# A change to a kernel

A Trainium2 kernel in raw Bass for eight cores. Each change is traced through the code before it is run; then its result is given, and at the end why.

## The inputs

From the reference program:

~~~python
D_MODEL = 1024
BATCH = 8
SEQ = 2048
DEPTH = 4
DEC_BATCH = 128
DEC_SEQ = 4
PAST_LEN = 16384
D_MIX = D_MODEL
D_POOL = D_MIX // 4
POOL_WINDOWS = (2, 4, 8, 16)
POOL_GROUPS = len(POOL_WINDOWS)
POOL_GC = D_POOL // POOL_GROUPS
POOL_PAST = max(POOL_WINDOWS) - 1
D_SCONV = (D_MIX - D_POOL) // 2
D_CCONV = D_MIX - D_POOL - D_SCONV
SCONV_K = 3
CCONV_K = 31
FFN_K = 3
D_FF = ((8 * D_MODEL // 3 + 127) // 128) * 128
D_IN = D_POOL + 3 * D_SCONV + 2 * D_CCONV
EPS = 1e-6
def setup_inputs(seed: int = 0) -> dict:
    key = jax.random.key(seed)
    ks = iter(jax.random.split(key, 32))
    def nrm(shape, s):
        return jax.random.normal(next(ks), shape, jnp.float32) * s
    return {
        "x_prompt": nrm((BATCH, SEQ, D_MODEL), 1.0),
        "x_sample": nrm((DEC_BATCH, DEC_SEQ, D_MODEL), 1.0),
        "c_prompt": nrm((BATCH, D_MODEL), 1.0),
        "c_sample": nrm((DEC_BATCH, D_MODEL), 1.0),
        "state_pool": nrm((DEPTH, DEC_BATCH, POOL_PAST, D_POOL), 1.0),
        "state_sconv": nrm((DEPTH, DEC_BATCH, SCONV_K - 1, D_SCONV), 1.0),
        "state_cconv": nrm((DEPTH, DEC_BATCH, CCONV_K - 1, D_CCONV), 0.5),
        "state_ffn": nrm((DEPTH, DEC_BATCH, FFN_K - 1, 2 * D_FF), 1.0),
        "w_ada": nrm((DEPTH, D_MODEL, 6 * D_MODEL), 0.5 * D_MODEL ** -0.5),
        "b_ada": nrm((DEPTH, 6 * D_MODEL), 0.01),
        "g_mix_pre": 1.0 + nrm((DEPTH, D_MODEL), 0.05),
        "g_mix_post": 1.0 + nrm((DEPTH, D_MODEL), 0.05),
        "g_ffn_pre": 1.0 + nrm((DEPTH, D_MODEL), 0.05),
        "g_ffn_post": 1.0 + nrm((DEPTH, D_MODEL), 0.05),
        "w_in": nrm((DEPTH, D_MODEL, D_IN), D_MODEL ** -0.5),
        "pool_w": nrm((DEPTH, POOL_GROUPS, POOL_GC, POOL_GC), POOL_GC ** -0.5),
        "pool_scale": 1.0 + nrm((DEPTH, D_POOL), 0.1),
        "sconv_w": nrm((DEPTH, SCONV_K, D_SCONV), SCONV_K ** -0.5),
        "cconv_w": nrm((DEPTH, CCONV_K, D_CCONV), CCONV_K ** -0.5),
        "cconv_b": nrm((DEPTH, D_CCONV), 0.01),
        "cln_g": 1.0 + nrm((DEPTH, D_CCONV), 0.05),
        "cln_b": nrm((DEPTH, D_CCONV), 0.01),
        "w_out": nrm((DEPTH, D_MIX, D_MODEL), D_MIX ** -0.5),
        "w_up": nrm((DEPTH, D_MODEL, 2 * D_FF), D_MODEL ** -0.5),
        "ffn_conv_w": nrm((DEPTH, FFN_K, 2 * D_FF), FFN_K ** -0.5),
        "w_down": nrm((DEPTH, D_FF, D_MODEL), D_FF ** -0.5),
    }
~~~

## The kernel

This version passes the check below. Parts that the changes do not touch are left out, as marked.

~~~python
import itertools
import numpy as np
import concourse.bass as bass
import concourse.mybir as mybir
from concourse.bass_utils import run_bass_kernel_spmd
F32 = mybir.dt.float32
BF16 = mybir.dt.bfloat16
AF = mybir.ActivationFunctionType
ALU = mybir.AluOpType
NCORES = 8
D = 1024
KC = 8
DEPTH = 4
SEQ = 2048
NS = 64
DP, DS, DC, DFF = 256, 384, 384, 2816
DIN = 2176
NFC = 44
NPAIR = 22
EPS = 1e-6
NPC = 512
NPIECE = SEQ // NPC
NCOL = NPC + NS
HP, HS, HC, HF = 15, 2, 30, 2
RPW = NPC + 28
OT_P, OT_S = 0, 2 * (HP + NS)
OT_C = OT_S + 3 * (HS + 32)
OT_F = OT_C + 3 * (HC + NS)
NOT = OT_F + NFC * (HF + 32)
PO = {}
_o = 0
for _n, _r in (("b_ada", 48), ("g_mix_pre", 8), ("g_mix_post", 8), ("g_ffn_pre", 8), ("g_ffn_post", 8),
               ("pool_scale", 2), ("sconv_w", 9), ("cconv_b", 3), ("cln_g", 3),
               ("cln_b", 3), ("ffn_conv_w", 132)):
    PO[_n] = _o
    _o += _r
# ... lines 37 to 43 stand in the diff
    return ("p", "s") if q == NPIECE - 1 else ("p",)
def ncols(seg):
    return NPC if seg == "p" else NS
class Done:
    def __init__(self, nc, name, known, step=1):
        self.sem, self.name, self.step, self.known = nc.alloc_semaphore(name), name, step, known
        self.value, self.made = 0, {}
    def inc(self, key):
        self.value += self.step
        self.made[key] = self.value
        return self.sem
    def at(self, key):
        if self.known is None:
            return self.made.get(key, self.step)
        return self.known[self.name][key]
class Queue:
    def __init__(self, engine):
        self.engine, self.past = engine, {}
    def wait_ge(self, done, key):
        v = done.at(key)
        if self.past.get(done.name, 0) < v:
            self.engine.wait_ge(done.sem, v)
            self.past[done.name] = v
class Banks:
    def __init__(self, banks):
        self.banks, self.last, self.of = list(banks), {}, {}
    def take(self, g):
        i = self.banks.pop(0)
        self.banks.append(i)
        before = self.last.get(i)
        self.last[i] = g
        return i, before
    def leave(self, i):
        self.banks.remove(i)
        return self.last[i]
def program(nc, known):
    def din(name, shape):
        return nc.dram_tensor(name, list(shape), F32, kind="ExternalInput").ap()
    def dout(name, shape):
        return nc.dram_tensor(name, list(shape), F32, kind="ExternalOutput").ap()
    xp_d = din("xp", [NPIECE, 128, KC * NPC])
    xs_d = din("xs", [128, KC * NS])
    cc_d = din("cc", [128, KC * 17])
    stp_d = din("st_pool", [DEPTH, 128, 2 * 16 * HP])
    sts_d = din("st_sconv", [DEPTH, 128, 3 * 16 * HS])
    stc_d = din("st_cconv", [DEPTH, 128, 3 * 16 * (HC + 4)])
    stf_d = din("st_ffn", [DEPTH, 128, NFC * 16 * HF])
    wada_d = din("w_ada", [DEPTH, 16, 128, KC * 384])
    pt_d = din("ptab", [128, DEPTH * NPT])
    cw_d = din("cconv_cw", [DEPTH, 128, 96 * 32])
    win_d = {name: din(f"w_in_{name}", [DEPTH, 128, KC * n]) for name, c0, n in WIN_PARTS}
    pw_d = din("pool_w", [2, 64, DEPTH * 2 * 64])
    wout_d = din("w_out", [DEPTH, KC, 128, KC * 128])
    wup_d = din("w_up", [DEPTH, NPAIR, 2, 128, KC * 128])
    wdn_d = din("w_down", [DEPTH, KC, 128, NPAIR * 128])
    gl_d = nc.dram_tensor("gated_rows", [3, 128, HC + NPC], BF16).ap()
    gls_d = nc.dram_tensor("gated_rows_s", [3, 128, 16 * (HC + 4)], BF16).ap()
    yp_d = dout("yp", [NPIECE, 128, KC * NPC])
    ys_d = dout("ys", [128, KC * NS])
# ... lines 103 to 109 stand in the diff
    def alloc(words):
        lo = top[0]
        top[0] += words
        assert top[0] <= nwords, top[0]
        return lo
    def at(lo, words, dt=F32):
        ap = arena[:, lo:lo + words]
        return ap if dt == F32 else ap.bitcast(dt)
    def new(words, dt=F32):
        return at(alloc(words), words, dt)
    def chunks(lo, n, dt):
        full = at(lo, n * (NCOL if dt == F32 else NCOL // 2), dt).rearrange("p (c n) -> p c n", c=n)
        return {"full": full, "p": [full[:, c, 0:NPC] for c in range(n)], "s": [full[:, c, NPC:NCOL] for c in range(n)],
                "sall": full[:, :, NPC:NCOL]}
    def prompt_chunks(n):
        full = new(n * NPC).rearrange("p (c n) -> p c n", c=n)
        return {"full": full, "p": [full[:, c, :] for c in range(n)]}
    X = [prompt_chunks(KC), chunks(alloc(KC * NCOL), KC, F32)]
    hm_lo = alloc(KC * NCOL // 2)
    hf_lo = alloc(KC * NCOL // 2)
    H = [chunks(hm_lo, KC, BF16), chunks(hf_lo, KC, BF16)]
    CAT = chunks(hf_lo, KC, BF16)
    AA = chunks(alloc(NPAIR * NCOL // 2), NPAIR, BF16)
    WR_lo = [alloc(WSLOT) for _ in range(NWS)]
    PT = new(DEPTH * NPT).rearrange("p (l n) -> p l n", l=DEPTH)
    DVA = [new(6 * KC * 17).rearrange("p (w c s) -> p w c s", w=6, c=KC) for _ in range(DEPTH)]
    ones_b = new(64, BF16)
    ones_f = new(128)
    invcnt = new(30).rearrange("p (c t) -> p c t", c=2)
    PW = new(DEPTH * 2 * 64, BF16).rearrange("p (l c n) -> p l c n", l=DEPTH, c=2)
    RS = [{"p": new(NPC)} for _ in range(2)]
    RS[1]["s"] = new(NS)
    SQ = new(NSQ * NPC // 2, BF16).rearrange("p (c n) -> p c n", c=NSQ)
    tn_lo = alloc(4 * NPC)
    TN = [at(tn_lo + i * NPC, NPC) for i in range(4)]
    TN2 = [at(tn_lo + i * 2 * NPC, 2 * NPC).rearrange("p (c n) -> p c n", c=2) for i in range(2)]
    HOT = new(16)
    HALO_P = [new(2 * HP).rearrange("p (c n) -> p c n", c=2) for _ in range(DEPTH)]
    HALO_S = [new(3 * HS).rearrange("p (c n) -> p c n", c=3) for _ in range(DEPTH)]
    HALO_C = [new(3 * HC // 2, BF16).rearrange("p (c n) -> p c n", c=3) for _ in range(DEPTH)]
# ... lines 150 to 192 left out
    for i in range(NACC):
        if i == 2:
            for _ in range(NUPB):
# ... lines 196 to 205 left out
    FF = chunks(ff_lo, KC, F32)
# ... lines 207 to 235 left out
    wh_in = [[Done(nc, f"wh_in{i}_{g}", known, 16) for g in range(2)] for i in range(NWS)]
    dones = [*gl_out, *gls_out, *rp_in, *rps_in, pe_done, act_done, dve_done, pt_in, cc_in, xs_in, *x_in[0], *x_in[1], *y_out, ys_out, stp_in, sts_in, stc_in, stf_in,
             *ot_out.values(), copied, pw_in, cw_in, *w_in,
             *[h for s in wh_in for h in s]]
    pe, act, dve, pool, sp = Queue(nc.tensor), Queue(nc.scalar), Queue(nc.vector), Queue(nc.gpsimd), Queue(nc.sync)
    wplan = []
    def plan_mod(l, blk):
        wplan.append((("ada", l, blk), wada_d[l, blk], KC, 384, ("mod", l, blk)))
    ada_at = {}
    def place(l, *places):
        for b, at_ in enumerate(places):
            ada_at.setdefault(at_, []).append((l, b))
    place(0, *[("start",)] * 6, *[("mix", -1)] * 2, *[("turn", -1)] * 6, ("up", 0, 0), ("up", 0, 1))
    place(1, *[("up", 0, j) for j in (3, 7, 11, 15, 19)], *[("mix", 0)] * 3, ("down", 0, 0), ("down", 0, 1),
          *[("up", 1, j) for j in (0, 2, 4, 6, 8, 10)])
    for l in (2, 3):
        t0 = 2 * l - 3
        place(l, ("up", t0, 14), ("up", t0, 18), *[("mix", t0)] * 2, ("down", t0, 0), ("down", t0, 1),
              *[("up", t0 + 1, j) for j in (3, 8, 13, 18)], ("mix", t0 + 1), ("down", t0 + 1, 0),
              *[("up", t0 + 2, j) for j in (0, 3, 6, 9)])
    def ada(*at_):
        return ada_at.get(at_, [])
    def unit(t):
        return UNITS[t] if 0 <= t < len(UNITS) else None
    def plan_down(u, mos):
        for mo in mos:
            wplan.append((("wd", *u, mo), wdn_d[u[0], mo], NPAIR, 128, ("o1", *u, mo, segs_of(u[1])[-1])))
    for b in ada("start"):
        plan_mod(*b)
    for t in range(-1, len(UNITS)):
        F, M = unit(t), unit(t + 1)
        if F:
            for j in range(NPAIR):
                wplan.append((("wu", *F, j), wup_d[F[0], j], KC, 256, ("u", *F, j, 1, segs_of(F[1])[-1])))
                for b in ada("up", t, j):
                    plan_mod(*b)
        if M:
            seg = segs_of(M[1])[-1]
            for name, c0, n in WIN_PARTS:
                wplan.append(((name, *M), win_d[name][M[0]], KC, n, (name, *M, n // 128 - 1, seg)))
# ... lines 276 to 282 stand in the diff
            for mo in range(KC):
                wplan.append((("wo", *M, mo), wout_d[M[0], mo], KC, 128, ("o0", *M, mo, seg)))
# ... lines 285 to 291 stand in the diff
    windex = {e[0]: i for i, e in enumerate(wplan)}
    def wview(key):
        i = windex[key]
        nk, n = wplan[i][2], wplan[i][3]
        return at(WR_lo[i % NWS], nk * n // 2, BF16).rearrange("p (k c) -> p k c", k=nk)
    def whalf(key, g):
        return at(WR_lo[windex[key] % NWS] + g * 512, 512, BF16).rearrange("p (k c) -> p k c", k=KC)
    norm_before = {}
    for stream in range(2):
        order = [(*u, which) for u in UNITS if u[1] % 2 == stream for which in ("pre0", "post0", "pre1", "post1")]
        norm_before.update(zip(order[1:], order))
    sq_order = []
    def squares_of(n, ks):
        if n:
            sq_order.extend((n, "p", k) for k in ks)
            if ks[-1] == KC - 1 and "s" in segs_of(n[1]):
                sq_order.extend([(n, "s", 0), None])
    for t in range(-1, len(UNITS)):
# ... lines 310 to 321 stand in the diff
            return SQ[:, sq_index[(n, seg, k)] % NSQ, :]
        return SQ[:, sq_index[(n, seg, 0)] % NSQ, k * NS:(k + 1) * NS]
    FREED_BY = {"mod": dve_done, "hb": act_done, "cg": dve_done, "bg": dve_done, "gb": act_done, "ga": dve_done, "up": act_done,
                "cv": act_done, "pm": act_done,  "ln1": dve_done, "ln2": dve_done, "o0": act_done, "o1": act_done, "u": act_done}
    def pe_program():
        def take(g):
            i, before = ring.take(g)
            ring.of[g] = bank[i]
            if before is not None:
                pe.wait_ge(FREED_BY[before[0]], ("free", before))
            return ring.of[g]
        def wait_weights(key):
            pe.wait_ge(w_in[windex[key] % NWS], key)
        def group(g, seg, nk, lhs, rhs, before=None):
            out = take(g)
            for k in range(nk):
                if before:
                    before(k)
                ins = nc.tensor.matmul(out[:, 0:ncols(seg)], lhsT=lhs(k), rhs=rhs(k), start=(k == 0), stop=(k == nk - 1))
            ins.then_inc(pe_done.inc(g), 1)
        def stat(n, k):
            pe.wait_ge(act_done, ("sq", n, "p", k))
            if k == 0 and n in norm_before:
                pe.wait_ge(act_done, ("ln", norm_before[n], "p"))
            nc.tensor.matmul(STAT[n[1] % 2]["p"], lhsT=ones_b, rhs=sq_buf(n, "p", k), start=(k == 0), stop=(k == KC - 1)
                             ).then_inc(pe_done.inc(("st", n, "p", k)), 1)
        def stat_s(n):
            if "s" not in segs_of(n[1]):
                return
            pe.wait_ge(act_done, ("sq", n, "s", 0))
            if "s" in segs_of(norm_before[n][1]):
                pe.wait_ge(act_done, ("ln", norm_before[n], "s"))
            else:
                before = ring.leave(6)
                pe.wait_ge(FREED_BY[before[0]], ("free", before))
            for k in range(KC):
                ins = nc.tensor.matmul(STAT[1]["s"], lhsT=ones_b, rhs=sq_buf(n, "s", k), start=(k == 0), stop=(k == KC - 1))
            ins.then_inc(pe_done.inc(("st", n, "s", 0)), 1)
        def mod_block(l, blk):
            wait_weights(("ada", l, blk))
# ... lines 362 to 368 left out
        def row(wname, sub, u, mo, nk, src, inside=None):
            wait_weights((wname, *u, mo))
            wv = wview((wname, *u, mo))
            for seg in segs_of(u[1]):
                group((f"o{sub}", *u, mo, seg), seg, nk, lambda k: wv[:, k, :], lambda k: src[seg][k], inside if seg == "p" else None)
# ... lines 374 to 379 left out
            return before
        def up_proj(t, F, M, P):
            l, q = F
            for j in range(NPAIR):
                for gv in range(2):
                    pe.wait_ge(wh_in[windex[("wu", l, q, j)] % NWS][gv], ("wu", l, q, j))
                    wv = whalf(("wu", l, q, j), gv)
                    for seg in segs_of(q):
                        before = h_ready(F, 1, seg) if j == 0 and gv == 0 else None
                        if P and seg == "p" and j == 0 and gv == 1:
                            before = lambda k: stat((*P, "post1"), 6) if k == 4 else None
                        if P and seg == "p" and j == 1 and gv == 0:
                            before = lambda k: stat((*P, "post1"), 7) if k == 0 else None
                        group(("u", l, q, j, gv, seg), seg, KC, lambda k: wv[:, k, :], lambda k: H[1][seg][k], before)
                if P and j == 1:
                    stat_s((*P, "post1"))
                if M and 7 <= j < 11:
                    stat((*M, "pre0"), 2 * (j - 7))
                    stat((*M, "pre0"), 2 * (j - 7) + 1)
                if M and j == 11:
                    stat_s((*M, "pre0"))
                for b in ada("up", t, j):
                    mod_block(*b)
        def mix_in(t, M):
            l, q = M
            segs = segs_of(q)
            def project(name, c, first=False):
                wait_weights((name, l, q))
                wv = wview((name, l, q))
                for seg in segs:
                    group((name, l, q, c, seg), seg, KC, lambda k: wv[:, k, c * 128:(c + 1) * 128], lambda k: H[0][seg][k],
                          h_ready(M, 0, seg) if first else None)
            for c in range(3):
                project("gb", c, first=(c == 0))
                project("ga", c)
            for ch in range(2):
                project("up", ch)
            for c in range(3):
                project("hb", c)
                project("cg", c)
# ... lines 420 to 425 stand in the diff
                    if seg == "p":
                        pe.wait_ge(rp_in[c], ("rp", l, q, c))
                    else:
                        pe.wait_ge(rps_in[c % 2], ("rps", l, c))
                    out = take(("cv", l, q, c, seg))
                    for i in range(8):
                        for g in range(4):
                            if seg == "p":
                                rhs = RP[c][:, g, 4 * i:4 * i + NPC]
                            else:
                                rhs = RPS[c % 2][:, g].rearrange("p (b j) -> p b j", j=HC + 4)[:, :, 4 * i:4 * i + 4]
                            ins = nc.tensor.matmul(out[32 * g:32 * g + 32, 0:ncols(seg)], lhsT=CW[:, (c * 4 + g) * 8 + i, :], rhs=rhs,
                                                   start=(i == 0), stop=(i == 7))
                    ins.then_inc(pe_done.inc(("cv", l, q, c, seg)), 1)
            for ch in range(2):
                pe.wait_ge(pw_in, ("pw", 1))
                for seg in segs:
                    pe.wait_ge(dve_done, ("pls", l, q, ch, seg))
                    group(("pm", l, q, ch, seg), seg, 1, lambda k: PW[:, l, ch, :],
                          lambda k: PLS[ch][:, 0:NPC] if seg == "p" else PLS[ch][:, NPC:NCOL])
        def layer_sums(M):
            l, q = M
            for seg in segs_of(q):
                o, n = (0, NPC) if seg == "p" else (NPC, NS)
                pe.wait_ge(dve_done, ("vs", l, q, 2, seg))
                group(("ln1", l, q, seg), seg, 1, lambda k: ones_f, lambda k: VS[:, o:o + n])
                pe.wait_ge(dve_done, ("vqs", l, q, 2, seg))
                group(("ln2", l, q, seg), seg, 1, lambda k: ones_f, lambda k: VQS[:, o:o + n])
        def mix_out(M, F):
            n = (*M, "post0")
            for seg in segs_of(M[1]):
                for c in range(2):
                    pe.wait_ge(act_done, ("cat", *M, c, seg))
                for c in range(2, 5):
                    pe.wait_ge(dve_done, ("cat", *M, c, seg))
                for c in range(5, 8):
                    pe.wait_ge(act_done, ("cat", *M, c, seg))
# ... lines 463 to 469 stand in the diff
            post1 = (*F, "post1") if F else None
            post0, pre1 = [(*M, which) if M else None for which in ("post0", "pre1")]
            if F:
# ... lines 473 to 518 stand in the diff
                stat_s(post1)
            elif M:
                stat(post0, KC - 1)
                stat_s(post0)
                for c in range(KC):
                    stat(pre1, c)
                stat_s(pre1)
                for b in ada("turn", t):
                    mod_block(*b)
        pe.wait_ge(dve_done, ("ones",))
        for b in ada("start"):
            mod_block(*b)
        for c in range(KC):
            stat((*UNITS[0], "pre0"), c)
        for t in range(-1, len(UNITS)):
            beside(t, unit(t), unit(t + 1), unit(t - 1))
    def act_program():
        def run(out, in_, func, **kw):
            return nc.scalar.activation(out=out, in_=in_, func=func, **kw)
        warmed = itertools.count()
        def warm(func):
            i = next(warmed) % 16
            run(HOT[:, i:i + 1], ones_f[:, 0:1], func)
        def square_free(n, seg, k):
            i = sq_index[(n, seg, k)]
            for key in sq_order[max(i - NSQ, 0):max(i - NSQ + 1, 0)]:
                if key:
                    act.wait_ge(pe_done, ("st", *key))
        def square_two(n, k):
            l, q, which = n
            x = X[q % 2]["full"]
            if l == 0 and which == "pre0":
                act.wait_ge(x_in[q % 2][k], ("x", q, k))
                act.wait_ge(x_in[q % 2][k + 1], ("x", q, k + 1))
            elif which == "pre0":
                act.wait_ge(dve_done, ("x", l - 1, q, 1, k + 1))
            else:
                act.wait_ge(dve_done, ("x", l, q, 0, k + 1))
            square_free(n, "p", k + 1)
            i = sq_index[(n, "p", k)] % NSQ
            run(SQ[:, i:i + 2, :], x[:, k:k + 2, 0:NPC], AF.Square).then_inc(act_done.inc(("sq", n, "p", k + 1)), 1)
            act_done.made[("sq", n, "p", k)] = act_done.value
        def square_samples(n, src):
# ... lines 562 to 571 left out
            i = sq_index[(n, "s", 0)] % NSQ
            run(SQ[:, i, :].rearrange("p (k n) -> p k n", k=KC), src["sall"], AF.Square).then_inc(act_done.inc(("sq", n, "s", 0)), 1)
        def root(n):
            for seg in segs_of(n[1]):
                act.wait_ge(pe_done, ("st", n, seg, KC - 1 if seg == "p" else 0))
                rs = RS[n[1] % 2][seg]
                if n in norm_before and seg in segs_of(norm_before[n][1]):
                    act.wait_ge(dve_done, ("rs_read", norm_before[n], seg))
                run(rs, STAT[n[1] % 2][seg], AF.Ln, bias=float(D * EPS)).then_inc(act_done.inc(("ln", n, seg)), 1)
            for seg in segs_of(n[1]):
                rs = RS[n[1] % 2][seg]
                act.wait_ge(act_done, ("ln", n, seg))
                run(rs, rs, AF.Exp, scale=-0.5).then_inc(act_done.inc(("rs", n, seg)), 1)
# ... lines 585 to 590 left out
        def row(u, sub, mo, dst):
            l, q = u
            n = (l, q, f"post{sub}")
            g = (f"o{sub}", l, q, mo, "p")
            act.wait_ge(pe_done, g)
            run(dst["p"][mo], ring.of[g], AF.Identity, scale=dvc(l, 3 * sub + 2, mo)).then_inc(act_done.inc(("y", n, mo, "p")), 1)
            square_free(n, "p", mo)
            run(sq_buf(n, "p", mo), ring.of[g], AF.Square).then_inc(act_done.inc(("sq", n, "p", mo)), 1)
            act_done.made[("free", g)] = act_done.value
            if "s" in segs_of(q):
                g = (f"o{sub}", l, q, mo, "s")
                act.wait_ge(pe_done, g)
                run(dst["s"][mo], ring.of[g][:, 0:NS], AF.Copy).then_inc(act_done.inc(("y", n, mo, "s")), 1)
                act_done.made[("free", g)] = act_done.value
                if mo == KC - 1:
                    square_samples(n, dst)
        def up_proj(F, M, P):
            l, q = F
            segs, first, last = segs_of(q), q == 0, q == NPIECE - 1
            def silu(j):
                nn = NCOL if "s" in segs else NPC
                gate = ACC[j % NACC][:, 0, 0:nn]
                act.wait_ge(dve_done, ("tap", l, q, 2 * j, segs[-1]))
                run(gate, gate, AF.Silu).then_inc(act_done.inc(("silu", l, q, j)), 1)
            for j in range(NPAIR):
                U, Us = UPB[j % NUPB]
                if j >= NUPB:
                    act.wait_ge(dve_done, ("tap", l, q, 2 * (j - NUPB) + 1, segs[-1]))
                if j >= NACC:
                    act.wait_ge(dve_done, ("a", l, q, j - NACC))
# ... lines 621 to 632 left out
                for gv in range(2):
                    i, ci = 2 * j + gv, j + gv * NPAIR
                    acc = ACC[j % NACC][:, gv]
# ... lines 636 to 656 left out
                if not last:
                    act.wait_ge(act_done, ("uc", l, q, 2 * j + 1))
                    run(HALO_F[l][:, j], U[:, :, NPC:NPC + HF], AF.Copy).then_inc(act_done.inc(("halo_j", l, q, j)), 1)
                    if j == NPAIR - 1:
                        act_done.made[("halo_f", l, q)] = act_done.value
                if P and j == 1:
                    root((*P, "post1"))
# ... lines 664 to 667 left out
                if M and j == 8 and "s" in segs_of(M[1]):
                    square_samples((*M, "pre0"), X[1])
                if M and j == 11:
                    root((*M, "pre0"))
                if M and 14 <= j < 18:
                    operand(M, 0, (2 * (j - 14), 2 * (j - 14) + 1))
            silu(NPAIR - 1)
        def mix_in(M, F):
            l, q = M
            segs = segs_of(q)
            def gate(name, i, c, func, scale=1.0):
                if i >= 2:
                    act.wait_ge(dve_done, ("gate_read", l, q, i - 2, segs[-1]))
                elif F:
                    act.wait_ge(dve_done, ("a", *F, NPAIR - 3))
                for seg in segs:
# ... lines 684 to 686 left out
                    run(dst, ring.of[g][:, 0:ncols(seg)], func, scale=scale).then_inc(act_done.inc(("free", g)), 1)
            for c in range(3):
                gate("gb", c, c, AF.Tanh, 0.5)
            for ch in range(2):
                if ch:
                    act.wait_ge(dve_done, ("up_read", l, q, 0))
                elif F:
                    act.wait_ge(dve_done, ("a", *F, NPAIR - 1))
                for seg in segs:
                    g = ("up", l, q, ch, seg)
                    act.wait_ge(pe_done, g)
                    if seg == "p":
                        run(UPx[0][:, HP:HP + NPC], ring.of[g], AF.Copy).then_inc(act_done.inc(("free", g)), 1)
                    else:
                        run(UPx[1][:, :, HP:HP + 4], by4(ring.of[g][:, 0:NS]), AF.Copy).then_inc(act_done.inc(("free", g)), 1)
            def first_tap(c):
                Z, Zs = ZB[c % 2]
                if c == 2:
                    act.wait_ge(dve_done, ("cat", l, q, 2, segs[-1]))
                for seg in segs:
                    act.wait_ge(dve_done, ("z" if seg == "p" else "zs", l, q, c))
                    dst = CA[c % 2][:, 0:NPC] if seg == "p" else by4(CA[c % 2][:, NPC:NCOL])
                    run(dst, Z[:, 0:NPC] if seg == "p" else Zs[:, :, 0:4], AF.Identity, scale=pcol(l, "sconv_w", c)
                        ).then_inc(act_done.inc(("ca0", l, q, c, seg)), 1)
                if not last:
                    run(HALO_S[l][:, c, :], Z[:, NPC:NPC + HS], AF.Copy).then_inc(act_done.inc(("halo_s", l, q, c)), 1)
            last = q == NPIECE - 1
            for c in range(3):
                gate("hb", 3 + c, c, AF.Copy)
                if c:
                    first_tap(c - 1)
            first_tap(2)
            act.wait_ge(dve_done, ("cat", l, q, 4, segs[-1]))
            for c in range(3):
                for seg in segs:
                    g = ("cv", l, q, c, seg)
                    o, n = (0, NPC) if seg == "p" else (NPC, NS)
                    act.wait_ge(pe_done, g)
                    run(VB[:, c, o:o + n], ring.of[g][:, 0:n], AF.Identity, scale=0.5, bias=pcol(l, "cconv_b", c)
                        ).then_inc(act_done.inc(("vb", l, q, c, seg)), 1)
                    act_done.made[("free", g)] = act_done.value
                    act.wait_ge(act_done, ("vb", l, q, c, seg))
                    run(VQ[:, c, o:o + n], VB[:, c, o:o + n], AF.Square).then_inc(act_done.inc(("vq", l, q, c, seg)), 1)
            for ch in range(2):
                for seg in segs:
                    g = ("pm", l, q, ch, seg)
                    act.wait_ge(pe_done, g)
                    run(CAT[seg][ch], ring.of[g][:, 0:ncols(seg)], AF.Identity, scale=pcol(l, "pool_scale", ch)
                        ).then_inc(act_done.inc(("cat", l, q, ch, seg)), 1)
                    act_done.made[("free", g)] = act_done.value
        def layer_root(M):
            l, q = M
            for seg in segs_of(q):
                act.wait_ge(dve_done, ("lnv", l, q, seg))
                run(LNR[seg], LNR[seg], AF.Ln, bias=float(EPS)).then_inc(act_done.inc(("lnl", l, q, seg)), 1)
            for seg in segs_of(q):
                act.wait_ge(act_done, ("lnl", l, q, seg))
                run(LNR[seg], LNR[seg], AF.Exp, scale=-0.5).then_inc(act_done.inc(("lnr", l, q, seg)), 1)
        def swish(M):
            l, q = M
            for seg in segs_of(q):
                o, n = (0, NPC) if seg == "p" else (NPC, NS)
                for c in range(3):
                    act.wait_ge(dve_done, ("ln", l, q, c, seg))
                    run(CAT[seg][5 + c], VB[:, c, o:o + n], AF.Silu, bias=pcol(l, "cln_b", c), scale=pcol(l, "cln_g", c)
                        ).then_inc(act_done.inc(("cat", l, q, 5 + c, seg)), 1)
        def beside(F, M, P):
            if F:
                up_proj(F, M, P)
            if M:
                mix_in(M, F)
            else:
                for k in range(KC):
                    act.wait_ge(y_out[k], ("y", P[1], k))
            if F:
                row(F, 1, 0, FF)
            if M:
                warm(AF.Ln)
                layer_root(M)
                warm(AF.Silu)
                swish(M)
# ... lines 768 to 796 stand in the diff
                row(F, 1, 7, FF)
                if not M:
                    root((*F, "post1"))
        act.wait_ge(dve_done, ("ones",))
        act.wait_ge(pt_in, ("pt",))
        act.wait_ge(cc_in, ("cc",))
        run(CT, CIN.rearrange("p (k s) -> p k s", k=KC), AF.Silu).then_inc(act_done.inc(("ct",)), 1)
        for k in range(0, KC, 2):
            square_two((*UNITS[0], "pre0"), k)
        root((*UNITS[0], "pre0"))
        operand(UNITS[0], 0, range(KC))
        for t in range(-1, len(UNITS)):
            beside(unit(t), unit(t + 1), unit(t - 1))
    def dve_program():
        v = nc.vector
        def per_token_rs():
            return RS[1]["s"].unsqueeze(1).to_broadcast([128, KC, NS])
        t_s = at(tn_lo, KC * NS).rearrange("p (k n) -> p k n", k=KC)
        t_s4 = t_s.rearrange("p k (b j) -> p k b j", j=4)
        def pre_two(u, sub, k):
            l, q = u
            n = (l, q, f"pre{sub}")
            if k == 0:
                dve.wait_ge(act_done, ("rs", n, "p"))
            if k >= 4:
                dve.wait_ge(act_done, ("h", l, q, sub, k - 3))
            v.tensor_tensor(out=TN2[k // 2 % 2], in0=X[q % 2]["full"][:, k:k + 2, 0:NPC],
                            in1=RS[q % 2]["p"].unsqueeze(1).to_broadcast([128, 2, NPC]), op=ALU.mult
                            ).then_inc(dve_done.inc(("t", n, k + 1)), 1)
            dve_done.made[("t", n, k)] = dve_done.value
            dve_done.made[("rs_read", n, "p")] = dve_done.value
        def pre_samples(u, sub):
            l, q = u
            n = (l, q, f"pre{sub}")
            if "s" not in segs_of(q):
                return
            dve.wait_ge(act_done, ("rs", n, "s"))
            dve.wait_ge(act_done, ("h", l, q, sub, 5))
            v.tensor_tensor(out=t_s, in0=X[1]["sall"], in1=per_token_rs(), op=ALU.mult).then_inc(dve_done.inc(("ts", n, 0)), 1)
            dve_done.made[("rs_read", n, "s")] = dve_done.value
# ... lines 837 to 857 left out
        def post_samples(u, sub, src):
            l, q = u
            n = (l, q, f"post{sub}")
            if "s" not in segs_of(q):
# ... lines 862 to 907 left out
        def mix_in(t, M, F):
            l, q = M
            segs, first, last = segs_of(q), q == 0, q == NPIECE - 1
            if F:
                dve.wait_ge(dve_done, ("a", *F, NPAIR - 1))
# ... lines 913 to 958 left out
            for ch in range(2):
# ... lines 960 to 967 left out
                if "s" in segs:
# ... lines 969 to 973 left out
                for seg in segs:
# ... lines 975 to 1011 left out
            def gated(c):
                Z, Zs = ZB[c % 2]
                if c == 2:
                    dve.wait_ge(act_done, ("ca0", l, q, 0, segs[-1]))
                    dve.wait_ge(dve_done, ("ca", l, q, 0, segs[-1], 2))
# ... lines 1017 to 1028 left out
                if "s" in segs:
# ... lines 1030 to 1044 left out
            def convolved(c):
                Z, Zs = ZB[c % 2]
                for kk in (1, 2):
                    for seg in segs:
# ... lines 1049 to 1056 left out
                for seg in segs:
# ... lines 1058 to 1077 left out
        def layer_norm(M):
            l, q = M
            segs = segs_of(q)
            dve.wait_ge(act_done, ("h", l, q, 0, KC - 1))
            for c in (1, 2):
                for seg in segs:
# ... lines 1084 to 1090 left out
            for seg in segs:
# ... lines 1092 to 1104 left out
            for seg in segs:
# ... lines 1106 to 1109 left out
            for seg in segs:
# ... lines 1111 to 1116 left out
            dve.wait_ge(dve_done, ("ln", l, q, 2, segs[-1]))
        def up_proj(t, F, M, P):
            l, q = F
            segs, first = segs_of(q), q == 0
# ... lines 1121 to 1124 left out
            if t:
                pe_last = UNITS[t - 1]
                dve.wait_ge(pe_done, ("o1", *pe_last, KC - 1, segs_of(pe_last[1])[-1]))
            def taps_of(j):
                U, Us = UPB[j % NUPB]
                for gv in range(2):
                    i, ci = 2 * j + gv, j + gv * NPAIR
                    acc = ACC[j % NACC][:, gv]
                    for kk in (1, 0):
                        wk = pcol(l, "ffn_conv_w", kk * NFC + ci)
                        for seg in segs:
# ... lines 1136 to 1143 left out
            def product(j):
                nn = NCOL if "s" in segs else NPC
                dve.wait_ge(act_done, ("silu", l, q, j))
                dve.wait_ge(dve_done, ("tap", l, q, 2 * j + 1, segs[-1]))
                v.tensor_tensor(out=AA["full"][:, j, 0:nn], in0=ACC[j % NACC][:, 0, 0:nn], in1=ACC[j % NACC][:, 1, 0:nn],
                                op=ALU.mult).then_inc(dve_done.inc(("a", l, q, j)), 1)
            for j in range(NPAIR):
# ... lines 1151 to 1153 left out
                if P and 1 < j <= 5:
                    if j == 2:
                        dve.wait_ge(act_done, ("h", l, q, 1, KC - 1))
                        if "s" in segs:
                            dve.wait_ge(dve_done, ("hs", l, q, 1))
                    post_two(P, 1, 2 * (j - 2), FF)
                if P and j == 6:
                    post_samples(P, 1, FF)
                if M and 12 <= j < 16:
                    if j == 12:
                        if P:
                            dve.wait_ge(dve_done, ("xs", *P, 1) if "s" in segs_of(P[1]) else ("x", *P, 1, KC - 1))
# ... lines 1166 to 1172 left out
            product(NPAIR - 1)
        def turn(t, M):
            segs = segs_of(M[1])
# ... lines 1176 to 1182 left out
            dve.wait_ge(dve_done, ("xs", *M, 0) if "s" in segs else ("x", *M, 0, KC - 1))
# ... lines 1184 to 1186 left out
        def beside(t, F, M, P):
# ... lines 1188 to 1195 left out
            if F and not M:
                for k in range(0, KC, 2):
                    post_two(F, 1, k, FF)
                post_samples(F, 1, FF)
# ... lines 1200 to 1219 left out
    def pool_program():
# ... lines 1221 to 1226 left out
        for i, (key, src, nk, n, _) in enumerate(wplan):
# ... lines 1228 to 1231 left out
            if key[0] == "wu" and key[3] == 16 and key[1:3] != UNITS[-1]:
                t = UNITS.index(key[1:3])
                if t:
                    pool.wait_ge(dve_done, ("x", *UNITS[t - 1], 1, KC - 1))
                    if "s" in segs_of(UNITS[t - 1][1]):
# ... lines 1237 to 1241 left out
            if key[0] == "wu" and key[2] == NPIECE - 2 and key[3] == 10:
                l = key[1]
                if l:
                    pool.wait_ge(act_done, ("acc", l - 1, NPIECE - 1, 2 * NPAIR - 1, "s"))
# ... lines 1246 to 1263 left out
    def sp_program():
# ... lines 1265 to 1273 left out
        def results(u):
            l, q = u
            for k in range(KC):
# ... lines 1277 to 1280 left out
                nc.sync.dma_start(out=yp_d[q, :, k * NPC:(k + 1) * NPC], in_=FF["p"][k]).then_inc(y_out[k].inc(("y", q, k)), 16)
# ... lines 1282 to 1326 left out
        def beside(t, F, M, P):
            if P and P[0] == DEPTH - 1:
                results(P)
            if F and F[1] == NPIECE - 1:
                sp.wait_ge(act_done, ("fst", F[0], NPAIR - 1, 1))
# ... lines 1332 to 1359 left out
def kernel(x_prompt, x_sample, c_prompt, c_sample, state_pool, state_sconv, state_cconv, state_ffn,
# ... lines 1361 to 1385 left out
    shared = {"ptab": ptab, "cconv_cw": cw.reshape(DEPTH, 128, 96 * 32),
# ... lines 1387 to 1389 left out
              "w_up": lay(f(w_up).reshape(DEPTH, KC, 128, 2, NPAIR, 128).transpose(0, 4, 3, 2, 1, 5)
                          ).reshape(DEPTH, NPAIR, 2, 128, KC * 128),
              "w_down": lay(f(w_down).reshape(DEPTH, NPAIR, 128, KC, 128).transpose(0, 3, 2, 1, 4)).reshape(DEPTH, KC, 128, NPAIR * 128)}
# ... lines 1393 to 1434 left out
~~~

## The check

Each version is built for the chip and then run in the instruction-level simulator with its race detector on. The run must end, and the outputs must be finite and agree with the reference within bounds. A version can fail by a data race, a semaphore race, a deadlock, NaN or inf, wrong values, a read of memory that it has not written, or a refusal by the build. The simulator fills memory that was never written with NaN and refuses most reads of bytes that still belong to an earlier tile.

## Change 1, to the kernel above

~~~diff
--- before.py
+++ after.py
@@ -37,7 +37,7 @@
 NPT = _o
 NWS = 5
 WSLOT = 1536
-NUPB, NACC, NSQ = 3, 4, 4
+NUPB, NACC, NSQ = 3, 4, 6
 WIN_PARTS = (("gb", 1792, 384), ("ga", 1408, 384), ("up", 0, 256), ("hb", 256, 384), ("cg", 1024, 384), ("bg", 640, 384))
 UNITS = [(l, q) for q0 in range(0, NPIECE, 2) for l in range(DEPTH) for q in (q0, q0 + 1)]
 def segs_of(q):
@@ -103,7 +103,7 @@
     ot_d = dout("o_tail", [DEPTH, 128, NOT])
     oop_d = dout("o_old_pool", [DEPTH, 128, 2 * 16 * HP])
     ooc_d = dout("o_old_cconv", [DEPTH, 128, 3 * 16 * (HC + 4)])
-    nwords = 53100
+    nwords = 53208
     arena = nc.alloc_sbuf_tensor("arena", [128, nwords], F32)
     psum = nc.alloc_psum_tensor("psum", [128, 4096], F32)
     top = [0]
@@ -276,7 +276,7 @@
         for b in ada("mix", t):
             plan_mod(*b)
         if F:
-            plan_down(F, range(2))
+            plan_down(F, range(3))
         for b in ada("down", t, 0):
             plan_mod(*b)
         if M:
@@ -285,7 +285,7 @@
         for b in ada("turn", t):
             plan_mod(*b)
         if F:
-            plan_down(F, range(2, 5))
+            plan_down(F, range(3, 5))
             for b in ada("down", t, 1):
                 plan_mod(*b)
             plan_down(F, range(5, KC))
@@ -310,12 +310,14 @@
         post1 = (*unit(t), "post1") if unit(t) else None
         pre0, post0, pre1 = [(*unit(t + 1), which) if unit(t + 1) else None for which in ("pre0", "post0", "pre1")]
         squares_of(pre0, range(KC))
-        squares_of(post1, range(2))
+        squares_of(post1, range(3))
+        sq_order.extend([None] if post1 else [])
         squares_of(post0, range(KC))
-        squares_of(pre1, range(4))
-        squares_of(post1, range(2, 4))
-        squares_of(pre1, range(4, KC))
-        squares_of(post1, range(4, KC))
+        squares_of(pre1, range(2))
+        squares_of(post1, range(3, 5))
+        squares_of(pre1, range(2, KC))
+        squares_of(post1, range(5, KC))
+        sq_order.extend([None] if post1 else [])
     sq_index = {key: i for i, key in enumerate(sq_order) if key}
     def sq_buf(n, seg, k):
         if seg == "p":
@@ -420,6 +422,9 @@
                 project("bg", c)
             for b in ada("mix", t):
                 mod_block(*b)
+        def mix_conv(M):
+            l, q = M
+            segs = segs_of(q)
             for c in range(3):
                 pe.wait_ge(cw_in, ("cw", l, q))
                 for seg in segs:
@@ -463,7 +468,7 @@
             for mo in range(KC):
                 row("wo", 0, M, mo, KC, CAT)
                 if F and mo == 0:
-                    stat((*F, "post1"), 1)
+                    stat((*F, "post1"), 2)
                 if mo:
                     stat(n, mo - 1)
         def beside(t, F, M, P):
@@ -473,46 +478,59 @@
                 up_proj(t, F, M, P)
             if M:
                 mix_in(t, M)
+            early = F and not (M and "s" in segs_of(M[1]))
             if F:
                 pe.wait_ge(dve_done, ("a", *F, NPAIR - 1))
-                row("wd", 1, F, 0, NPAIR, AA, lambda k: layer_sums(M) if M and k == 18 else None)
+            if early:
+                row("wd", 1, F, 0, NPAIR, AA)
+            if M:
+                mix_conv(M)
+            if F and not early:
+                row("wd", 1, F, 0, NPAIR, AA)
+            if F:
+                row("wd", 1, F, 1, NPAIR, AA, lambda k: layer_sums(M) if M and k == 18 else None)
+                stat(post1, 0)
+                row("wd", 1, F, 2, NPAIR, AA)
+                stat(post1, 1)
             elif M:
                 layer_sums(M)
-            if F:
-                row("wd", 1, F, 1, NPAIR, AA)
-                stat(post1, 0)
             for b in ada("down", t, 0):
                 mod_block(*b)
             if M:
                 mix_out(M, F)
             if F and M:
                 def last_sums(k):
-                    if k == 12:
+                    if k == 10:
                         stat(post0, KC - 1)
-                def first_half(k):
-                    if k == 11:
-                        for c in range(4):
-                            stat(pre1, c)
-                def second_half(k):
-                    if k == 8:
-                        stat(post1, 2)
+                def sums_01(k):
+                    if k == 16:
+                        stat(pre1, 0)
+                        stat(pre1, 1)
+                def sums_25(k):
+                    if k == 5:
+                        stat(pre1, 2)
+                        stat(pre1, 3)
+                    if k == 17:
                         stat(post1, 3)
-                        for c in range(4, KC):
-                            stat(pre1, c)
-                row("wd", 1, F, 2, NPAIR, AA, last_sums)
+                        stat(post1, 4)
+                        stat(pre1, 4)
+                        stat(pre1, 5)
+                def sums_67(k):
+                    if k == 6:
+                        stat(pre1, 6)
+                        stat(pre1, 7)
+                row("wd", 1, F, 3, NPAIR, AA, last_sums)
                 stat_s(post0)
-                row("wd", 1, F, 3, NPAIR, AA)
-                row("wd", 1, F, 4, NPAIR, AA, first_half)
+                row("wd", 1, F, 4, NPAIR, AA, sums_01)
                 for b in ada("down", t, 1):
                     mod_block(*b)
-                row("wd", 1, F, 5, NPAIR, AA, second_half)
+                row("wd", 1, F, 5, NPAIR, AA, sums_25)
+                row("wd", 1, F, 6, NPAIR, AA, sums_67)
                 stat_s(pre1)
-                row("wd", 1, F, 6, NPAIR, AA)
-                stat(post1, 4)
                 row("wd", 1, F, 7, NPAIR, AA)
                 stat(post1, 5)
             elif F:
-                for mo in range(2, KC):
+                for mo in range(3, KC):
                     row("wd", 1, F, mo, NPAIR, AA)
                     stat(post1, mo - 1)
                 stat(post1, KC - 1)
@@ -768,29 +786,28 @@
                 warm(AF.Ln)
             if F:
                 row(F, 1, 1, FF)
+                row(F, 1, 2, FF)
             if M:
                 act.wait_ge(act_done, ("cat", *M, 7, segs_of(M[1])[-1]))
                 for mo in range(KC):
                     row(M, 0, mo, MX)
                 root((*M, "post0"))
                 square_two((*M, "pre1"), 0)
+            if F:
+                row(F, 1, 3, FF)
+            if M:
                 square_two((*M, "pre1"), 2)
             if F:
-                row(F, 1, 2, FF)
-                row(F, 1, 3, FF)
+                row(F, 1, 4, FF)
             if M:
                 square_two((*M, "pre1"), 4)
                 square_two((*M, "pre1"), 6)
                 if "s" in segs_of(M[1]):
                     square_samples((*M, "pre1"), X[1])
-                if F:
-                    root((*M, "pre1"))
             if F:
-                row(F, 1, 4, FF)
                 row(F, 1, 5, FF)
             if M:
-                if not F:
-                    root((*M, "pre1"))
+                root((*M, "pre1"))
                 operand(M, 1, range(KC))
             if F:
                 row(F, 1, 6, FF)
~~~

### Trace

1. The hunks in order.
- `NSQ` 4→6: the SQ ring of square buffers, with `sq_index[...] % NSQ` and `square_free`.
- `nwords` 53100→53208: the SBUF arena.
- `plan_down(F, range(2))`→`range(3)`, and `range(2, 5)`→`range(3, 5)`: weight load order over 5 WR slots.
- `sq_order`: post1 split 3/2/3 with two added `None`, pre1 split 2/6.
- `mix_in` on PE is cut; `mix_conv(M)` holds the cv and pm groups.
- `mix_out`: `stat((*F,"post1"), 2)` in place of 1.
- PE `beside`: `early`, `wd` row 0 before or after `mix_conv`, `layer_sums` in row 1, rows 3 to 6 with stats inside them; PSUM ring and STAT banks.
- ACT `beside`: new order of `row(F,1,..)`, `square_two` and `root`.

2. Space. SQ is `NSQ * NPC // 2` words: 1024 before, 1536 now, which is +512 words (2048 B) per partition. The arena grows by 108 words (432 B) to 212832 B, against 212992 B if 208 KiB is usable. Whether 404 words were spare before depends on omitted allocations, so the total cannot be formed. `assert top[0] <= nwords` would catch an overrun; nothing printed shows one.

3. Weight order. The plan is wd 0,1,2, mods ("down",t,0), wo 0..7, turn mods, wd 3,4, mods ("down",t,1), wd 5..7. PE uses rows 0,1,2, then `ada("down", t, 0)`, `mix_out`, rows 3,4, `ada("down", t, 1)`, rows 5,6,7. With M missing it uses rows 0..2, then 3..7. The orders agree; moving row 0 ahead of `mix_conv` crosses no planned weight, as cv uses CW and pm uses PW.

4. SQ positions, F and M without samples, base b even: pre0 at 0..7; post1 0,1,2 at 8..10, None 11; post0 12..19; pre1 0,1 at 20,21; post1 3,4 at 22,23; pre1 2..7 at 24..29; post1 5,6,7 at 30..32, None 33. The total of 34 is even, so every pair starts at slot 0, 2 or 4 and `SQ[:, i:i+2, :]` stays inside. At t=-1 the total is 24. With samples in M the total is 40, with samples in F it is 36: parity holds.

5. Does a pair overwrite a square still to be read? `square_free(n, "p", k + 1)` tests only position i-6 of the second element. Positions 20,21 wait for 15 (post0 3); 24,25 for 19; 26,27 for 21 (pre1 1); 28,29 for 23 (post1 4). In each case PE issues the first element's stat earlier, and the Trainium skill states that matmuls complete in program order.

With samples in M, pre1 2,3 sit at 28,29 over (post0 s, None) and nothing is waited for there. `root((*M, "post0"))` has already waited for `("st", n, "s", 0)`, and that closes it.

6. The next pre0 pair at 38,39 lies over (post1 7, None). ACT's `root((*P, "post1"))` at j == 1 waits for stat 7. The line issuing the pre0 squares is omitted, but for l > 0 their wait on `("x", l - 1, q, 1, k + 1)` depends on the root's result. For l = 0 the omitted line decides; no fault is visible.

7. Accumulation order. Post1 stats go 0 (after row 1), 1 (after row 2), 2 (in `mix_out`), 3,4 (row 5, k == 17), 5 (after row 7), then 6,7 in the next `up_proj`. Pre1 goes 0,1 in row 4, 2..5 in row 5, 6,7 in row 6. `start` and `stop` fall on 0 and 7. F and M are on opposite streams, so their STAT banks differ.

8. Do the new stats wait on each other in a cycle? ACT squares pre1 6,7 after stat post1 4, which PE issues in row 5 at k == 17; that stat needs `row(F, 1, 4)`, which ACT runs earlier. PE needs pre1 6,7 only in row 6. ACT's `row(F, 1, 4)` needs group 4, whose k == 16 stats need pre1 0,1, squared before row 3. No cycle here.

9. PSUM ring size. `psum` has 4096 fp32 columns, that is 8 banks of 512. STAT[0]["p"] and STAT[1]["p"] each take 512 columns on 128 partitions, thus a whole bank by the Trainium skill's PSUM page, and both are open at once (post1 of F beside post0 and pre1 of M). The list that builds the ring is omitted, but at most 6 banks can remain, among them 6. At the first sample statistic, pre0 of (0,3), `ring.leave(6)` removes bank 6 for good, since it then serves sample sums. At most 5 remain.

10. Early row 0 with 6 banks, M=(1,0), F=(0,1): takes are o1 0, cv 0,1,2, pm 0,1: six. The seventh, o1 1, waits for o1 0 to be freed, which ACT does after its `mix_in`; that `mix_in` has all it needs. This closes, with no bank spare.

11. When F has samples: F=(0,3), M=(1,2). `early = F and not (M and "s" in segs_of(M[1]))`; q = 2 has only "p", so early is true. `row("wd", 1, F, 0, NPAIR, AA)` loops over `segs_of(3)` = ("p","s") and takes two banks. This turn comes after bank 6 has left.

Takes by ring place, 5 places: o1 0 p → place 0; o1 0 s → 1; cv 0 → 2; cv 1 → 3; cv 2 → 4; pm 0 → place 0 again. `take` finds `before` = o1 0 p, and `pe.wait_ge(FREED_BY[before[0]], ("free", before))` waits on act_done.

12. Who frees o1 0 p? Only ACT `row`: `act_done.made[("free", g)] = act_done.value`. ACT `beside` calls `mix_in(M, F)` first and `row(F, 1, 0, FF)` after it. At the end of ACT `mix_in` stands, for ch = 0, `g = ("pm", l, q, ch, seg)` and `act.wait_ge(pe_done, g)`. So ACT waits for pm 0; PE holds pm 0 back until ACT has run row 0. act_done cannot pass that value, because ACT's own later instructions make it. A sixth bank would only move the stop to pm 1.

13. Was this wait present before? Row 0 then followed the cv and pm groups, so ACT could finish `mix_in` without any o1 bank being free. The non-early branch keeps that order for M=(l,3). The exception in `early` looks at the samples of M only, never at those of F.

14. Weighing. The slot rotation, weight order and accumulation order hold as far as they are printed; arena space stays open. The cyclic wait between PE (`take` for pm 0) and ACT (`mix_in` waiting for pm 0) at F=(0,3), M=(1,2) is certain on every schedule, since both queues are in program order. Earlier turns fit the ring exactly. The forecast is a hang part-way through the run.

Verdict before the run: it deadlocks (chance of passing: 5 in 100).

### Result

The version deadlocked.

~~~text
DeadlockException: Deadlock detected!
simulate(): machine quiescent with 5 timeline(s) still parked — deadlock:
  Core 0: PE waits for ACT, ACT waits for PE.
  Core 0: PE is stuck at I-12767 (EventSemaphore, just before kernel.py:342): act_done (Sem101) is 2351 and must be >= 2355. ACT I-25892 (Activation, kernel.py:555) would add 1, but comes 1 instruction after I-25891, where ACT is stuck; 1677 more instructions would add to it.
  Core 0: ACT is stuck at I-25891 (EventSemaphore, just before kernel.py:555): pe_done (Sem100) is 1317 and must be >= 1318. PE I-12768 (Matmult, kernel.py:342) would add 1, but comes 1 instruction after I-12767, where PE is stuck; 954 more instructions would add to it.
  Core 0: SP is stuck at I-39198 (EventSemaphore, just before kernel.py:1318): dve_done (Sem102) is 2113 and must be >= 2263. DVE I-33533 (TensorScalarPtr, kernel.py:1112) would add 1, but comes 1 instruction after I-33532, where DVE is stuck; 1481 more instructions would add to it.
  Core 0: PL is stuck at I-38041 (EventSemaphore, just before kernel.py:1280): pe_done (Sem100) is 1317 and must be >= 1323. PE I-12768 (Matmult, kernel.py:342) would add 1, but comes 1 instruction after I-12767, where PE is stuck; 954 more instructions would add to it.
  Core 0: DVE is stuck at I-33532 (EventSemaphore, just before kernel.py:1112): pe_done (Sem100) is 1317 and must be >= 1320. PE I-12768 (Matmult, kernel.py:342) would add 1, but comes 1 instruction after I-12767, where PE is stuck; 954 more instructions would add to it.
~~~

## Trying a fix

Steps 11 and 12 found this: PE at 2351 of 2355 is `take` for pm 0 wanting o1 0 p freed, after ACT's two cat and row 0's two increments; ACT wants pm 0 itself, `pe_done` 1318. The repair must also bar units F with samples from `early`.

~~~diff
--- before.py
+++ after.py
@@ -479,5 +479,5 @@
             if M:
                 mix_in(t, M)
-            early = F and not (M and "s" in segs_of(M[1]))
+            early = F and "s" not in segs_of(F[1]) and not (M and "s" in segs_of(M[1]))
             if F:
                 pe.wait_ge(dve_done, ("a", *F, NPAIR - 1))
~~~

With F=(0,3), row 0 now follows cv and pm, so ACT can finish `mix_in` before any o1 bank must be freed. Once bank 6 has left, each turn has samples in F or M and takes this order. For M with samples, the sixth take from row 0 on, ln2 s, waits only for o1 0, freed before `layer_root`. The risk is the sample columns of row 2, written earlier into `FF`, whose overlaps stand in left-out lines. A pass is more likely. Chance of passing: 80 in 100.

The patched version passed the check.

The run confirms the cure: the simulator ran to the end, though the patched version was not run on a chip. Three turns, F=(l,3) with M=(l+1,2) for l = 0, 1, 2, give up the early row 0; the others keep their order. "must also bar" is too strong: as far as the waits go, ACT could instead run `row(F, 1, 0, FF)` before its pm loop in those turns; whether the bytes of `FF` are free at that point stands in left-out lines. The feared overlap in `FF`, a guess at left-out lines, did not show.

## Why change 1 failed

The rule, from the code: `take` makes PE wait until the engine that `FREED_BY` names has freed the bank's previous group, and ACT frees an o1 group only in `row`, after its `mix_in`. An o1 bank must therefore not come round until PE has taken a bank for the last group for which `mix_in` waits. Before the change, row 0 followed all cv and pm groups. A chip would hang too: the code's two waits are circular, and the Trainium skill's hang page lists unsatisfiable semaphore waits as a cause.

The trace in hindsight. The forecast before the run was right. Steps 11 and 12 decided it. Step 14 is false in "Earlier turns fit the ring exactly": the turn F=(0,2), M=(0,3) takes six cv and four pm groups, ten on five banks, and lives by ACT freeing them in turn. The counts in steps 2, 4 and 5 hold.

Step 9 could only bound the ring, its list being left out; the message's wait fits five. The claim in step 12 that a sixth bank moves the stop to pm 1 follows from the code and was not run. Step 2's arena doubt is settled: the build got past the assert. Step 6 rested on an omitted line, and the order of step 8 stands in the patched version, which runs through.

To carry over. When a matmul group is issued earlier than groups that rotate through the same PSUM banks, count the takes until its bank comes round, with two per group where the unit has samples, and check that the freeing engine reaches its release before it waits, itself or through another engine, for the group that reuses the bank or for any that PE issues after it.
